# A change to a kernel

A Trainium2 kernel in raw Bass. Each change is traced through the code before it is run; then its result is given, and at the end why.

## The inputs

From the reference program:

~~~python
D_MODEL = 1024
BATCH = 1
SEQ = 1024
DEPTH = 2
DEC_BATCH = 8
DEC_SEQ = 8
PAST_LEN = 1024
PAGE_SIZE = 128
N_HEADS = 16
QK_NOPE = 64
QK_ROPE = 32
V_HEAD = 64
Q_LORA = 512
KV_LORA = 256
ROPE_THETA = 10000.0
ATTN_SCALE = (QK_NOPE + QK_ROPE) ** -0.5
Q_BLOCK = 128
POOL_WINDOWS = (2, 4, 8, 16)
N_GROUPS = 4
GROUP_W = D_MODEL // N_GROUPS
POOL_BUF = 16 - 1
D_FF = 2816
CONV_W = 3
CONV_BUF = CONV_W - 1
N_MIXERS = 2
N_MLA_LAYERS = (DEPTH + 1) // 2
N_POOL_LAYERS = DEPTH // 2
EPS = 1e-6
kernel_name = 'hybrid_mla_pool_convffn_step'
~~~

The reference program's inputs, by name, type and shape:

~~~text
x_prompt: float32 [1, 1024, 1024]
x_sample: float32 [8, 8, 1024]
cache_kv_latent: float32 [1, 80, 128, 256]
cache_k_rope: float32 [1, 80, 128, 32]
state_pool: float32 [1, 8, 15, 1024]
state_conv: float32 [2, 8, 2, 5632]
page_table: int32 [8, 8]
c_prompt: float32 [1, 1024]
c_sample: float32 [8, 1024]
ada_w: float32 [2, 1024, 6144]
ada_b: float32 [2, 6144]
norm_mix_pre: float32 [2, 1024]
norm_mix_post: float32 [2, 1024]
norm_ffn_pre: float32 [2, 1024]
norm_ffn_post: float32 [2, 1024]
mla_w_dq: float32 [1, 1024, 512]
mla_q_norm: float32 [1, 512]
mla_w_uq: float32 [1, 512, 1536]
mla_w_dkv: float32 [1, 1024, 288]
mla_kv_norm: float32 [1, 256]
mla_w_uk: float32 [1, 256, 16, 64]
mla_w_uv: float32 [1, 256, 16, 64]
mla_w_o: float32 [1, 1024, 1024]
pool_w: float32 [1, 4, 256, 256]
pool_scale: float32 [1, 1024]
ffn_w_up: float32 [2, 1024, 5632]
ffn_conv_w: float32 [2, 3, 5632]
ffn_conv_b: float32 [2, 5632]
ffn_w_down: float32 [2, 2816, 1024]
~~~

## The kernel

This version passes the check below. Parts that the changes do not touch are left out, as marked.

~~~python
import numpy as np
import concourse.bass as bass
from concourse import mybir
from contextlib import ExitStack
F32 = mybir.dt.float32
F32R = mybir.dt.float32r
I32 = mybir.dt.int32
ALU = mybir.AluOpType
ACT = mybir.ActivationFunctionType
AX = mybir.AxisListType
P = 128
D_MODEL, SEQ, DEC_B, DEC_S = 1024, 1024, 8, 8
D_FF, CONV_W = 2816, 3
KT = D_MODEL // P
NS = DEC_B * DEC_S
NT = SEQ + NS
# ... lines 17 to 22 left out
SHIFT_MIX, SCALE_MIX, GATE_MIX, SHIFT_FFN, SCALE_FFN, GATE_FFN = range(0, SIX, KT)
# ... lines 24 to 32 left out
class Norm:
    def __init__(self, k, name, src, sq, banks, root):
        self.src, self.sq, self.banks, self.root = src, sq, banks, root
        self.tiles = src.shape[1]
        self.slots = len(sq)
        s = lambda what: k.sem(f"{name}_{what}")
        self.squared, self.added, self.summed = s("squared"), s("added"), s("summed")
        self.logged, self.rooted = s("logged"), s("rooted")
        self.adds = self.tiles.bit_length() - 1
    def bank(self, c):
        return self.banks[min(c, len(self.banks) - 1)][:, 0:CHUNKS[c][1]]
    def act_squares(self, act, c, tiles=None):
        t0, n = CHUNKS[c]
        first, end = tiles or (0, self.tiles)
# ... lines 47 to 73 left out
class Kernel:
    def __init__(self, nc, ctx, io):
        self.nc, self.ctx, self.io, self.sems = nc, ctx, io, []
        self.x = self.sbuf(ctx, "x", [P, KT, NT])
        self.ada = self.sbuf(ctx, "ada", [P, 2, SIX, N_SEQ])
        self.eps = self.sbuf(ctx, "eps", [P, 1])
        self.psum = ctx.enter_context(nc.psum_tensor("psum", [P, 8, 512], F32))
        self.banks = [self.psum[:, i, :] for i in range(8)]
# ... lines 82 to 88 left out
    def sbuf(self, ctx, name, shape, dt=F32):
        return ctx.enter_context(self.nc.sbuf_tensor(name, shape, dt))
    def sem(self, name):
        self.sems.append(self.nc.alloc_semaphore(name=name))
        return self.sems[-1]
# ... lines 94 to 97 left out
def fold_gain(k, dve, layer, which):
    first, one = ((SCALE_MIX, 1.0), (GATE_MIX, 0.0), (SCALE_FFN, 1.0), (GATE_FFN, 0.0))[which]
# ... lines 100 to 117 left out
ODD_W = PAIR_W - QT * P
KV_W = 2 * LT * P
CACHE_W = KV_LORA + LT * PAGE + PAGE
UNITS = QT + LT + 1
# ... lines 122 to 126 left out
def front_stage(k, m):
    nc, io = k.nc, k.io
    ROPE_UNIT = QT + LT
    ADA_SLOTS = 3
    with ExitStack() as own:
# ... lines 132 to 135 left out
        raw = [k.sbuf(own, f"proj_raw{s}", [P, UNITS * P]) for s in range(2)]
        w_hi = k.sbuf(own, "proj_w_hi", [P, KT, UNITS * P], F32R)
        w_lo = k.sbuf(own, "proj_w_lo", [P, KT, UNITS * P], F32R)
# ... lines 139 to 164 left out
        raw_in = [k.sem(f"proj_raw_in{s}") for s in range(2)]
# ... lines 166 to 352 left out
        def _(dve):
# ... lines 354 to 383 left out
            def low(c, kt):
# ... lines 385 to 387 left out
                dve.scalar_tensor_tensor(h_lo[:, kt, o:o + n], scaled[:, kt % 2, 0:n], shift[:, kt, 0:1],
                                         h_hi[:, kt, o:o + n], ALU.add, ALU.subtract).then_inc(e_lo, 1)
# ... lines 390 to 415 left out
            def cq_lo_chunk(c):
                t0, w = CHUNKS[c]
                dve.wait_ge(cq_hi, c + 1)
                dve.tensor_tensor(m.cq_lo[:, :, t0:t0 + w], cq[:, :, t0:t0 + w], m.cq_hi[:, :, t0:t0 + w],
                                  ALU.subtract).then_inc(cq_lo, 1)
# ... lines 421 to 427 left out
            def turn_keys(c):
                t0, w = CHUNKS[c]
                bank = banks[ROPE_UNIT]
                cols = slice(t0, t0 + w)
# ... lines 432 to 436 left out
                dve.tensor_tensor(rot_tmp[64:P, 0:w], bank[0:64, 0:w], ktab[0:64, cols], ALU.mult).then_inc(rot, 1)
                dve.tensor_tensor(m.kr[64:P, cols], bank[64:P, 0:w], ktab[64:P, cols], ALU.mult).then_inc(rot, 1)
                dve.wait_ge(rot, 5 * c + 2)
                dve.tensor_tensor(m.kr[64:P, cols], m.kr[64:P, cols], rot_tmp[64:P, 0:w], ALU.add).then_inc(rot, 1)
# ... lines 441 to 491 left out
        def _(pe):
# ... lines 493 to 546 left out
            def products(c, kt, j):
# ... lines 548 to 550 left out
                first, end = entry_cols(c)
# ... lines 552 to 589 left out
def mla_prompt_stage(k, m):
    nc, io = k.nc, k.io
    STEPS = 2 * QB
    with ExitStack() as own:
        raw = [m.first_pair, k.sbuf(own, "pair_raw1", [P, ODD_W])[:]]
# ... lines 595 to 613 left out
        raw_in = [k.sem(f"pair_raw_in{s}") for s in range(2)]
# ... lines 615 to 623 left out
        o_done = k.sem("o_done")
# ... lines 625 to 631 left out
        KV_FIRST = [("k", 0), ("k", 1), ("v", 0)]
        SLOTS = [[*KV_FIRST, ("r", 0), ("n", 0), ("v", 1), ("r", 1), ("n", 1), ("r", 2), ("n", 2)],
# ... lines 634 to 637 left out
        ROPE_JOBS = NC
# ... lines 639 to 648 left out
        def _(sp):
            def load(i):
                if i >= 2:
                    sp.wait_ge(job_done, jobs_before(i - 1))
                w = ODD_W if i % 2 else PAIR_W
                sp.dma_start(raw[i % 2][:, 0:w], io["pair_w"][i][:, 0:w]).then_inc(raw_in[i % 2], 16)
# ... lines 655 to 704 left out
        def at(i, n, ahead):
            over, m = divmod(n + ahead, STEPS)
            return STEPS * i + n + ahead, i + over, m
# ... lines 708 to 722 left out
        def _(act):
            act.wait_ge(const_in, 32)
            def split(i, s, n):
                act.wait_ge(raw_in[s], n - 16 * (1 - s))
                act.wait_ge(job_done, jobs_before(i))
                act.activation(wq_hi[:, 0:split_w(i)], raw[s][:, KV_W:KV_W + split_w(i)], ACT.Copy).then_inc(wq_hi_ready, 1)
# ... lines 729 to 762 left out
            def first_half(N, i, n):
                s, w, o = n % 2, min(n_blocks(n), 4) * P, turn_at(n)
                act.wait_ge(turned, N + 1)
                wait(act, o_done, PAIRED * i + n // 2)
                act.activation(prob_t[s][:, 0:w], turn_bank[:, o:o + w], ACT.Copy).then_inc(turned_a, 1)
            def copy_late(group):
                if group:
# ... lines 770 to 772 left out
                    act.activation(late_rows[:], late_out, ACT.Copy).then_inc(late_copied, 1)
# ... lines 774 to 785 left out
            act.activation(wq_hi[:], raw[0][:, KV_W:PAIR_W], ACT.Copy).then_inc(wq_hi_ready, 1)
# ... lines 787 to 796 left out
        def _(dve):
            def place_rope(s):
                dve.tensor_copy(keys[s][64:P, 0, :], m.kr[64:P, 0:SEQ])
                dve.tensor_copy(keys[s][0:64, 1, :], m.kr[0:64, 0:SEQ]).then_inc(keys_init, 1)
            place_rope(0)
            dve.wait_ge(const_in, 32)
            def split(i, s):
                dve.wait_ge(wq_hi_ready, i + 1)
                w = split_w(i)
                dve.tensor_tensor(wq_lo[:, 0:w], raw[s][:, KV_W:KV_W + w], wq_hi[:, 0:w], ALU.subtract).then_inc(wq_lo_ready, 1)
            def cross_rope(i, c):
                t0, w = CHUNKS[c]
                number = ROPE_JOBS * (i // 2) + c
                dve.wait_ge(job_a, jobs_before(i) + jobs(i).index(("r", c)) + 1)
                wait(dve, roped, number)
                for dst, src in ((slice(0, 64), slice(64, P)), (slice(64, P), slice(0, 64))):
                    dve.tensor_tensor(by_sin[dst, 0:w], rope[src, t0:t0 + w], rot[src, 1, t0:t0 + w], ALU.mult)                       .then_inc(crossed, 1)
            def place_rope_rows(i, part, s):
# ... lines 815 to 818 left out
                dve.tensor_copy(q[s][to:to + 32, hh, :], rope[src:src + 32, 0:SEQ]).then_inc(rope_placed, 1)
                if i % 2 == 0:
                    for odd in range(2):
                        src = 64 * half + 32 * odd
                        dve.tensor_copy(m.qs[to:to + 32, 2 * (i + odd) + hh, :], rope[src:src + 32, SEQ:NT])                           .then_inc(rope_sampled, 1)
# ... lines 824 to 845 left out
            def second_half(N, i, n):
# ... lines 847 to 850 left out
                wait(dve, o_done, PAIRED * i + n // 2)
                dve.tensor_copy(prob_t[s][:, 512:w], turn_bank[:, 512:w]).then_inc(turned_d, 1)
            def attended(_, i, n):
# ... lines 854 to 856 left out
                dve.wait_ge(o_done, PAIRED * i + 4 * half + 4)
# ... lines 858 to 898 left out
        def _(pool):
            for i in range(0, HP, 2):
                for c in range(NC):
                    t0, w = CHUNKS[c]
                    part = rope[:, t0:t0 + w]
                    number = ROPE_JOBS * (i // 2) + c
                    pool.wait_ge(crossed, 2 * number + 2)
                    pool.tensor_tensor(part, part, rot[:, 0, t0:t0 + w], ALU.mult).then_inc(by_cos, 1)
                    pool.wait_ge(by_cos, number + 1)
                    pool.tensor_tensor(part, part, by_sin[:, 0:w], ALU.add).then_inc(roped, 1)
        @block.tensor
        def _(pe):
# ... lines 911 to 968 left out
            def values(N, i, n, s):
# ... lines 970 to 980 left out
                last.then_inc(o_done, 1)
# ... lines 982 to 1028 left out
def mla_sample_stage(k, m):
    nc, io = k.nc, k.io
    KEYS = PAST + NS
    SLOTS = 4
    with ExitStack() as own:
# ... lines 1034 to 1048 left out
        cache_in = [k.sem(f"cache_in{s}") for s in range(SLOTS)]
# ... lines 1050 to 1052 left out
        s_done, masked, max_done = k.sem("ss_done"), k.sem("smasked"), k.sem("smax_done")
        exp_done, sum_inv, normed = k.sem("sexp_done"), k.sem("ssum_inv"), k.sem("snormed")
        turned, turned_a, turned_d = k.sem("sturned"), k.sem("sturned_a"), k.sem("sturned_d")
# ... lines 1056 to 1069 stand in the diff
        @block.scalar
        def _(act):
            act.wait_ge(ql_done, 1)
            for hh in range(2):
                for t in range(LT):
                    dst = q_lat[:, t].rearrange("p s (a h t) -> p s a h t", h=2, t=DEC_S)[:, :, :, hh, :]
                    src = k.banks[2 * hh + t].rearrange("p (a s t) -> p s a t", s=DEC_B, t=DEC_S)
                    act.activation(dst, src, ACT.Copy).then_inc(ql_out, 1)
            act.wait_ge(new_done, 1)
            act.activation(new_rows[:], new_bank[0:NS, 0:KV_LORA], ACT.Copy).then_inc(new_out, 1)
# ... lines 1080 to 1086 left out
            for b in range(DEC_B):
                act.wait_ge(turned, b + 1)
                wait(act, o_done, b - 1)
                act.activation(prob_t[b % 2][:, 0:512], turn_bank[:, 0:512], ACT.Copy)
                act.activation(prob_t[b % 2][0:NS, PAST:PAST + P], turn_bank[0:NS, PAST:PAST + P], ACT.Copy)\
# ... lines 1092 to 1097 stand in the diff
                   .then_inc(o_out, 1)
        @block.vector
        def _(dve):
            dve.memset(q_rot[:], 0.0).then_inc(zeroed, 1)
            dve.wait_ge(zeroed, 1)
            for hh, r in ((0, slice(64, P)), (1, slice(0, 64))):
# ... lines 1104 to 1130 left out
            for b in range(DEC_B):
                dve.wait_ge(turned, b + 1)
                wait(dve, o_done, b - 1)
                dve.tensor_copy(prob_t[b % 2][:, 512:PAST], turn_bank[:, 512:PAST]).then_inc(turned_d, 1)
# ... lines 1135 to 1140 stand in the diff
        def _(pe):
            for t in range(LT):
                for a in range(HP):
                    for hh in range(2):
                        r = slice(64 * hh, 64 * hh + 64)
# ... lines 1146 to 1148 left out
            for t in range(LT):
                last = pe.transpose(new_bank[0:NS, t * P:(t + 1) * P], m.ckv[:, t, SEQ:NT], k.ident[:])
# ... lines 1151 to 1153 left out
            def score(b):
                s = b % SLOTS
                if b >= 2:
                    pe.wait_ge(cache_in[s], 16 * PAGES * (b // SLOTS + (s >= 2)))
# ... lines 1158 to 1168 left out
                pe.matmul(new, q[LT], m.kr[:, SEQ:NT], start=False, stop=True).then_inc(s_done, 1)
            pe.wait_ge(rot_set, 1)
            score(0)
            for b in range(DEC_B):
# ... lines 1173 to 1190 left out
                last.then_inc(o_done, 1)
            pe.wait_ge(o_out, DEC_B)
# ... lines 1193 to 1199 left out
class Latents:
    def __init__(self, k, ctx):
        self.o = k.x
        self.first_pair = k.x[:, KT - 2:KT, :].rearrange("p k n -> p (k n)")[:, 0:PAIR_W]
        self.ckv = k.sbuf(ctx, "ckv", [P, LT, NT])
        self.kr = k.sbuf(ctx, "kr", [P, NT])
        self.qs = k.sbuf(ctx, "qs", [P, HEADS, NS])
        self.wuk = k.sbuf(ctx, "wuk", [P, HP, KV_LORA])
        self.table = k.sbuf(ctx, "page_table", [1, DEC_B * PAGES], I32)
        self.base = k.nc.sbuf_base
        size = 4 * PAGES * CACHE_W
        self.cache = [k.nc.alloc_sbuf_tensor_at(f"cache{s}", [P, PAGES, CACHE_W], F32, offset=self.base + s * size)
                      for s in range(2)]
        self.wuv = k.nc.alloc_sbuf_tensor_at("wuv", [P, LT, HEADS * V_DIM], F32, offset=self.base + 2 * size)
# ... lines 1214 to 1216 left out
        at = [sp.snap(sp.value_load(self.table[0:1, b * PAGES + j:b * PAGES + j + 1], min_val=0, max_val=N_POOL - 1)
                      * size) for j in range(PAGES)]
        for j in range(PAGES):
            sp.dma_start(dst[:, j, :], pool_rows[bass.ds(at[j], size)].rearrange("(p n) -> p n", p=P)).then_inc(sem, 16)
def mla(k):
    with ExitStack() as own:
        m = Latents(k, own)
        with ExitStack() as latent:
            base = k.nc.sbuf_base
            m.cq_hi = k.sbuf(latent, "cq_hi", [P, QT, NT], F32R)
            m.cq_lo = k.sbuf(latent, "cq_lo", [P, QT, NT], F32R)
            m.x_squares = k.nc.alloc_sbuf_tensor_at("x_squares0", [P, KT, MAXC], F32, offset=base)
            base += 4 * KT * MAXC
            m.room = [k.nc.alloc_sbuf_tensor_at(f"ada_w{s}", [P, KT * LATE_W], F32, offset=base + s * 4 * KT * LATE_W)
                      for s in range(2)]
            front_stage(k, m)
# ... lines 1233 to 1240 stand in the diff
SW = BUF + DEC_S
SAMPLE_AT = SEQ // 2
HALF = (SAMPLE_AT, SAMPLE_AT + NS)
START = (0, SAMPLE_AT)
PIECES = (1, 2)
T = (HALF[0] // 2, HALF[1] // 2)
# ... lines 1247 to 1253 stand in the diff
G, U, D = range(3)
POOL_ORDER = (0, 2, 1, 3)
POOL_BY_POOL = (0, 1)
IN_ORDER = list(range(KT))
BY_GROUP = [g * GT + mo for g in POOL_ORDER for mo in range(GT)]
def width(half, lc):
    return T[half] - NS if half and lc else T[half]
def piece(half, c):
    n = HALF[half] // PIECES[half]
    return slice(c * n, c * n + n)
# ... lines 1264 to 1270 left out
def two_each(first, step=1):
    return [first + step * (i // 2) for i in range(KT)]
def paced(first, each=1):
    ticks = [t for t in range(first, first + 4 * KT) if t % SLOTS]
    whole = [t for t in ticks for _ in range(each)][:2 * KT]
    return [whole[:KT], whole[KT:]]
class Plan:
    def __init__(self, norms, entries=(), windows=None, products=()):
        self.norms, self.entries = norms, entries
        self.windows, self.products = windows, products
AFTER_OUT_A = Plan(
    [("y", IN_ORDER, [[2 * i + 1 for i in range(KT)], [2 * i + 2 for i in range(KT)]], (16, 17),
      [two_each(18), [22] * GT * 2 + [23] * GT * 2], None),
# ... lines 1284 to 1299 stand in the diff
WINDOWS_BY_POOL = [[(0, 48, 51), (1, 52, 57)], [(0, 48, 50), (1, 51, 53)]]
PAST_PUT, KEPT_PUT = 40, 70
SAMPLE_WINDOWS = [(0, 55, 56), (1, 57, 58), (2, 59, 61), (3, 62, 64)]
LAST_A = Plan([("y", IN_ORDER, Y_SQUARES[0], (15, 15), paced(17), None)])
LAST_B = Plan([("y", IN_ORDER, [[0] * KT, [1] * (KT // 2) + [3] * (KT // 2)], (1, 3), [[3] * KT, [5] * KT], (4, 5, 5))])
LAST_SUM_AT = 11
# ... lines 1306 to 1321 stand in the diff
        self.state = sb("state", [P, 2 * PAIRS, 18])
        self.carry = sb("carry", [P, 2 * PAIRS, 2])
        self.sq = sb("sq", [P, 2, T[1]])
        self.stat = sb("stat", [P, 2, 2, T[1]])
        self.scaled = sb("scaled", [P, 2, T[1]])
        self.ones = sb("ones", [P, 1])
        self.ls = sb("ls", [P, KT])
        self.head = sb("head", [P, len(WINDOWS), BUF])
        self.scaled_s = self.sq[:].rearrange("p a n -> p (a n)")[:, 0:KT * NS].rearrange("p (k t) -> p k t", k=KT)
        sem = lambda name: k.sem("t_" + name)
        self.raw_in = [sem(f"raw_in{i}") for i in range(2)]
# ... lines 1333 to 1336 left out
        self.lo_ready = sem("lo_ready")
        self.o_hi_ready, self.o_lo_ready = sem("o_hi_ready"), sem("o_lo_ready")
# ... lines 1339 to 1350 left out
        self.window_d, self.window_p, self.window_f = sem("window_d"), sem("window_p"), sem("window_f")
# ... lines 1352 to 1371 left out
class PoolRoom:
    def __init__(self, t, half):
        room = t.rooms[half]
        self.span = BUF + SAMPLE_AT
        n = GT * self.span
        sums = [room[:, i * n:(i + 1) * n].rearrange("p (k n) -> p k n", k=GT) for i in range(4)]
        self.sums_d, self.sums_p = sums[0:2], sums[2:4]
        at = 4 * n
        self.w = room[:, at:at + KT * GT * P].rearrange("p (k n) -> p k n", k=KT)
        at += KT * GT * P
        if half:
            n = KT * DEC_B * SW
            self.hs = room[:, at:at + n].rearrange("p (k s n) -> p k s n", k=KT, s=DEC_B)
            at += n
            packed = room[:, 2 * GT * self.span:2 * GT * self.span + KT * N_SEQ * BUF]
            self.past = packed[:, 0:KT * DEC_B * BUF].rearrange("p (k s n) -> p k s n", k=KT, s=DEC_B)
            self.kept = packed.rearrange("p (k s n) -> p k s n", k=KT, s=N_SEQ)
            self.tail = room[:, at:at + KT * BUF].rearrange("p (k n) -> p k n", k=KT)
            at += KT * BUF
            n = GT * DEC_B * SW
            self.sums_s = [room[:, at + i * n:at + (i + 1) * n].rearrange("p (k s n) -> p k s n", k=GT, s=DEC_B)
                           for i in range(2)]
# ... lines 1394 to 1397 left out
class Chain:
    def __init__(self, k, t, half, host, layer, gates, entries, plan, by_pool, earlier=None):
        self.k, self.t, self.half, self.host, self.plan, self.earlier = k, t, half, host, plan, earlier
        self.T = T[half]
        part = lambda l, first: k.ada[:, l, first:first + KT, :]
        self.gates = [part(l, first) for l, first in gates]
        self.scales = [part(l, first) for l, first, _ in entries]
        self.shifts = [part(l, first) for l, _, first in entries]
        self.by_pool = by_pool
        self.by_dve = [kt for kt in range(KT) if kt not in by_pool]
        base = lambda name: earlier.after[name] if earlier else 0
        names = ("ring", "norm", "exit", "exit_s", "entry", "entry_s", "low", "low_s", "by_dve", "by_pool",
                 "window_d", "window_p", "window_f", "product", "pool")
        self.at = {name: base(name) for name in names}
        exits = len(gates)
        ffn = sum(kind == "ffn" for kind, _, _ in plan.entries)
        own = {"ring": 2 * (KT - 1) * len(plan.norms), "norm": 2 * len(plan.norms), "exit": exits,
               "exit_s": exits * half, "entry": len(entries), "entry_s": len(entries) * half,
               "low": 2 * KT * ffn, "low_s": ffn * half, "by_dve": 2 * exits * len(self.by_dve),
               "by_pool": 2 * exits * len(by_pool)}
        if plan.windows:
            self.room = PoolRoom(t, half)
            of = lambda by: sum(window_ops(half, g) for g in range(len(WINDOWS)) if (g in POOL_BY_POOL) == by)
            own |= {"window_d": of(False), "window_p": of(True) + half * sum(doublings(g) for g in range(4)),
                    "window_f": len(POOL_BY_POOL) + half * len(WINDOWS),
                    "product": 2 * len(WINDOWS), "pool": 1}
        self.after = {name: self.at[name] + own.get(name, 0) for name in names}
        self.ring = {}
        for tick in range(TICKS):
            for n, lc, i, _ in self.squares(tick):
                if i:
                    self.ring[n, lc, i] = self.at["ring"] + len(self.ring)
# ... lines 1430 to 1436 left out
        for n, (_, _, _, at, _, _) in enumerate(self.plan.norms):
# ... lines 1438 to 1457 left out
        for n, (_, _, _, _, ticks, at) in enumerate(self.plan.norms):
# ... lines 1459 to 1471 left out
        for f, (kind, _, at) in enumerate(self.plan.entries):
# ... lines 1473 to 1475 left out
        for v, at in enumerate(self.plan.products):
# ... lines 1477 to 1497 left out
        if kt in self.by_pool:
# ... lines 1499 to 1505 left out
    def finished(self, eng):
        t = self.t
        eng.wait_ge(t.gated, 2 * KT * self.after["exit"])
        if self.by_pool:
            eng.wait_ge(t.x_by_pool, self.after["by_pool"])
        if self.plan.entries:
            eng.wait_ge(t.low, self.after["low"])
            if self.half:
                eng.wait_ge(t.low_s, self.after["low_s"])
    def room_free(self, eng):
        eng.wait_ge(self.t.up_done[U], before(PAIRS * self.host))
    def act(self, act, tick):
# ... lines 1518 to 1529 left out
        for n, lc, i, kt in self.squares(tick):
# ... lines 1531 to 1546 left out
        for f, kind, lc, kt in self.entered(tick - 1):
# ... lines 1548 to 1566 left out
        for f, kind in self.closed(tick, 3):
# ... lines 1568 to 1573 left out
            act.activation(dst, by_seq(t.scaled_s), ACT.Copy).then_inc(t.put_s, 1)
        if self.plan.windows and self.half and tick == PAST_PUT:
            act.wait_ge(t.past_in, 16)
            act.activation(self.room.hs[:, :, :, 0:BUF], self.room.past, ACT.Copy).then_inc(t.past_put, 1)
        if self.plan.windows and self.half and tick == KEPT_PUT:
            act.wait_ge(t.window_f, self.after["window_f"])
            act.wait_ge(t.put_s, self.at["entry_s"] + 1)
            act.activation(self.room.kept[:, :, 1:, :], self.room.hs[:, :, :, DEC_S:], ACT.Copy)
            act.activation(self.room.kept[:, :, 0, :], self.room.tail, ACT.Copy).then_inc(t.kept_put, 1)
# ... lines 1583 to 1589 left out
    def dve(self, dve, tick):
# ... lines 1591 to 1594 left out
        for f, kind, lc, kt in self.entered(tick):
# ... lines 1596 to 1607 left out
        for f, lc, kt in lows:
# ... lines 1609 to 1621 left out
        for f, kind in self.closed(tick, 4):
            if kind == "ffn":
                dve.wait_ge(t.put_s, self.at["entry_s"] + f + 1)
                dve.tensor_tensor(t.h[1][:, 1, :, SAMPLE_AT:], t.scaled_s, t.h[1][:, 0, :, SAMPLE_AT:],
                                  ALU.subtract).then_inc(t.low_s, 1)
# ... lines 1627 to 1647 left out
        for n, e, lc, kt in self.applied(tick):
# ... lines 1649 to 1669 left out
    def dve_low(self, dve, f, lc, kt):
# ... lines 1671 to 1673 left out
        dve.scalar_tensor_tensor(t.h_tile(self.half, 1, lc, kt), t.scaled[:, i % 2, 0:width(self.half, lc)],
                                 self.shifts[f][:, kt, 0:1], t.h_tile(self.half, 0, lc, kt),
                                 ALU.add, ALU.subtract).then_inc(t.low, 1)
# ... lines 1677 to 1685 left out
    def dve_finals(self, dve, tick):
        t, W = self.t, self.room.span
        lo = BUF if self.half else 2 * BUF
        for g, _, at in WINDOWS_BY_POOL[self.half]:
            if at == tick:
# ... lines 1691 to 1693 left out
                dve.scalar_tensor_tensor(h, total, 1.0 / WINDOWS[g], h, ALU.mult, ALU.subtract).then_inc(t.window_f, 1)
        for g, _, at in SAMPLE_WINDOWS[:len(WINDOWS) * self.half]:
            if at == tick:
# ... lines 1697 to 1703 left out
                done.then_inc(t.window_f, 1)
# ... lines 1705 to 1714 left out
    def dve_window(self, dve, g, step):
# ... lines 1716 to 1739 left out
        dve.scalar_tensor_tensor(h[:, :, lo:W], total[:, :, lo:W], 1.0 / WINDOWS[g], h[:, :, lo:W],
                                 ALU.mult, ALU.subtract).then_inc(t.window_d, 1)
    def pool(self, pool, tick):
        k, t = self.k, self.t
        for n, lc, i, kt in self.squares(tick):
# ... lines 1745 to 1752 left out
        for n, e, lc, kt in self.applied(tick):
# ... lines 1754 to 1765 left out
    def pool_window(self, pool, g, step):
# ... lines 1767 to 1772 left out
        if step == 0:
# ... lines 1774 to 1776 left out
            if g:
                pool.wait_ge(t.window_f, self.at["window_f"] + POOL_BY_POOL.index(g))
# ... lines 1779 to 1782 left out
        elif step == n:
            pool.tensor_tensor(total[:, :, BUF:lo], total[:, :, BUF:lo],
                               t.head[:, g].unsqueeze(1).to_broadcast([P, GT, BUF]), ALU.mult).then_inc(t.window_p, 1)
# ... lines 1786 to 1788 left out
    def pool_sample_window(self, pool, g, step):
        t, sums = self.t, self.room.sums_s
        hs = self.room.hs[:, g * GT:(g + 1) * GT]
        if step == 0:
            pool.wait_ge(t.put_s, self.at["entry_s"] + 1)
            if g:
                pool.wait_ge(t.window_f, self.at["window_f"] + len(POOL_BY_POOL) + g)
# ... lines 1796 to 1800 left out
    def pe(self, pe, tick):
        t = self.t
        for n, lc in self.sums(tick):
# ... lines 1804 to 1807 left out
            if n >= 2:
                pe.wait_ge(t.pool_evac, 2 * self.after["product"])
            pe.matmul(t.stat_bank[lc][:, 0:self.T], t.ones[:].to_broadcast([P, P]), self.stat(n, lc), start=True, stop=True).then_inc(t.summed, 1)
        for v, g, lc in self.products(tick):
            v += self.at["product"]
            of = lambda by: [x for x in range(g + 1) if (x in POOL_BY_POOL) == by]
            if g in POOL_BY_POOL:
                pe.wait_ge(t.window_f, self.at["window_f"] + len(of(True)))
# ... lines 1816 to 1822 stand in the diff
            for mo in range(GT):
                for i in range(GT):
                    last = pe.matmul(t.pool_bank[mo][:, 0:self.T], self.room.w[:, g * GT + i, mo * P:(mo + 1) * P],
                                     t.y[self.half][:, g * GT + i, BUF + lc * self.T:BUF + lc * self.T + self.T],
                                     start=i == 0, stop=i == GT - 1)
                last.then_inc(t.pool_done, 1)
def tail_stage(k):
    nc, io = k.nc, k.io
    with ExitStack() as own:
        t = Tail(k, own)
        mix, ffn = (GATE_MIX, GATE_FFN)
        every = list(range(KT))
        ffn_in = lambda l: (l, SCALE_FFN, SHIFT_FFN)
        chains = []
        for half, host, plan, gates, entries, by_pool in (
                (0, -1, AFTER_OUT_A, [(0, mix)], [ffn_in(0)], every[0::2]),
                (1, 0, AFTER_OUT_B, [(0, mix)], [ffn_in(0)], every),
                (0, 1, BETWEEN[0], [(0, ffn), (1, mix)], [(1, SCALE_MIX, SHIFT_MIX), ffn_in(1)], every),
                (1, 2, BETWEEN[1], [(0, ffn), (1, mix)], [(1, SCALE_MIX, SHIFT_MIX), ffn_in(1)], every),
# ... lines 1842 to 1848 stand in the diff
        number = {what: o for o, what in enumerate(order)}
        def slot(s, n):
            if s == "out":
                return (n + 1) % 3
            return G if s == D and n == N_PAIRS - 2 else s
        def unit(s, n):
            if s == "out":
                return io["wo"][n % KT]
# ... lines 1857 to 1881 left out
        def down_bank(r):
            if r < LAST_DOWN:
                return t.down_bank[r % 2]
            return [*t.down_bank, *t.up_bank[G]][(r - LAST_DOWN) % 4]
        block = own.enter_context(nc.Block())
# ... lines 1887 to 1894 stand in the diff
            def keep_state(layer):
                for s in (G, U):
# ... lines 1897 to 1903 stand in the diff
                chain.room_free(sp)
                sp.dma_start(chain.room.w, io["pool_w"]).then_inc(t.pool_w_in, 16)
                if chain.half:
# ... lines 1907 to 1909 left out
                sp.dma_start(io["pool_out"], chain.room.kept).then_inc(t.pool_out, 16)
            def give_x(chain, lc, first=0, end=KT):
                t0, w = START[chain.half] + lc * chain.T, chain.T
# ... lines 1913 to 1920 stand in the diff
                    sp.dma_start(t.head[:], io["pool_head"]).then_inc(t.const_in, 16)
                if o == 3:
# ... lines 1923 to 1927 left out
            for n in range(N_PAIRS):
                load(number[U, n])
# ... lines 1930 to 1956 left out
        def _(pool):
            pool.memset(t.y[0][:, :, 0:BUF], 0.0).then_inc(t.zeroed, 1)
# ... lines 1959 to 1965 left out
            for tick in range(SLOTS):
                chains[5].pool(pool, tick)
        def out_bank(j, c):
            half = j // KT
            cols = piece(half, c)
# ... lines 1971 to 1977 stand in the diff
            elif s == D:
                if n == 0:
                    act.wait_ge(t.out_done, out_before(OUT_UNITS))
                elif n == N_PAIRS - 2:
                    act.wait_ge(t.up_done[G], before(N_PAIRS))
                else:
                    act.wait_ge(t.down_done, 4 * before(min(n, N_PAIRS - 2)))
            elif n == 0:
                act.wait_ge(t.out_done, out_before(OUT_UNITS - 1 + s))
            else:
                act.wait_ge(t.up_done[s], before(n))
            act.activation(t.w_hi[slot(s, n)][:], t.raw[o % 2][:], ACT.Copy).then_inc(t.hi_ready, 1)
        def up_bank(s, n, c):
            return t.up_bank[s][c if half_of(n) else n % PAIRS % 2]
        def evacuate(act, s, n, c):
            q, p = divmod(n, PAIRS)
            layer, half = divmod(q, 2)
            m, cols = 2 * p + s, piece(half, c)
# ... lines 1996 to 2024 left out
        def silu(act, n):
            act.wait_ge(t.conv_step[G], conv_steps(G, n + 1))
            gate = t.conv[G][:, 0:HALF[half_of(n)]]
            act.activation(gate, gate, ACT.Silu).then_inc(t.silu_done, 1)
        def put_g(act, n, c):
            cols = piece(half_of(n), c)
# ... lines 2031 to 2035 left out
                else:
                    act.wait_ge(t.down_done, 4 * before(unit + 1))
# ... lines 2038 to 2053 stand in the diff
                half, kt = divmod(j, KT)
                for lc in range(2):
                    chains[0].act(act, 2 * j + lc)
                    if lc < PIECES[half]:
                        cols = piece(half, lc)
                        act.wait_ge(t.out_done, out_before(j) + lc + 1)
                        act.activation(t.y[half][:, kt, BUF + cols.start:BUF + cols.stop],
                                       out_bank(j, lc), ACT.Copy).then_inc(t.out_evac, 1)
                if j + 3 < OUT_UNITS:
# ... lines 2063 to 2105 left out
        def split_lo(dve, s, n):
            o = number[s, n]
            dve.wait_ge(t.hi_ready, o + 1)
            i = slot(s, n)
            dve.tensor_tensor(t.w_lo[i][:], t.raw[o % 2][:], t.w_hi[i][:], ALU.subtract).then_inc(t.lo_ready, 1)
        def convolve(dve, s, n, lc):
# ... lines 2112 to 2114 left out
            cols = piece(half, lc)
            first, last = (0, SAMPLE_AT) if s == G else (cols.start, min(cols.stop, SAMPLE_AT))
            u, conv = t.u[s], t.conv[s]
# ... lines 2118 to 2133 left out
        def multiply(dve, n, lc):
            cols = piece(half_of(n), lc)
# ... lines 2136 to 2139 left out
        def split_g(dve, n, lc):
            cols = piece(half_of(n), lc)
# ... lines 2142 to 2144 left out
        def accumulate(dve, r):
            m, c, kt = down_tile(r)
            q, p = divmod(m, PAIRS)
            cols = piece(q % 2, c)
            y, out = t.y[q % 2][:, kt, BUF + cols.start:BUF + cols.stop], down_bank(r)[:, 0:cols.stop - cols.start]
            dve.wait_ge(t.down_done, r + 1)
            if p < 2:
                if chains[q].by_pool:
                    dve.wait_ge(t.x_by_pool, chains[q].after["by_pool"])
                dve.tensor_copy(y, out).then_inc(t.acc_done, 1)
            else:
                dve.tensor_tensor(y, out, y, ALU.add).then_inc(t.acc_done, 1)
# ... lines 2157 to 2173 stand in the diff
                chains[0].dve(dve, 2 * j)
                chains[0].dve(dve, 2 * j + 1)
                if j + 3 < OUT_UNITS:
                    split_lo(dve, "out", j + 3)
                elif j + 2 == OUT_UNITS:
                    split_lo(dve, G, 0)
# ... lines 2180 to 2253 left out
            for tick in range(SLOTS):
                chains[5].dve(dve, tick)
        @block.tensor
        def _(pe):
# ... lines 2258 to 2264 stand in the diff
                    pe.wait_ge(t.out_evac, KT - 4 + 2 * (j % 2) + c + 1)
# ... lines 2266 to 2273 stand in the diff
                    pe.matmul(bank, t.w_hi[slot("out", j)][:, o], lo, start=False, stop=False)
                    last = pe.matmul(bank, t.w_lo[slot("out", j)][:, o], hi, start=False, stop=kt == KT - 1)
                last.then_inc(t.out_done, 1)
            def down(r):
                m, c, kt = down_tile(r)
                first = m - m % 2
                i = slot(D, m)
                cols = piece(half_of(m), c)
                bank = down_bank(r)[:, 0:cols.stop - cols.start]
                pe.wait_ge(t.lo_ready, number[D, m] + 1)
                pe.wait_ge(t.g_lo_ready, before(first + 1) + c + 1)
                if r >= LAST_DOWN + 4:
                    pe.wait_ge(t.acc_done, r - 3)
                elif r >= LAST_DOWN + 2:
                    pe.wait_ge(t.evac[G], before(N_PAIRS))
# ... lines 2289 to 2297 left out
            def bank_free(s, n, c):
                half, p = half_of(n), n % PAIRS
                if n < 2:
                    pe.wait_ge(t.out_evac, out_before(OUT_UNITS - 2 + s) + n + 1)
# ... lines 2302 to 2307 left out
            def up(s, n, c):
                q, p = divmod(n, PAIRS)
                half = q % 2
                cols = piece(half, c)
# ... lines 2312 to 2314 left out
                pe.wait_ge(t.lo_ready, number[s, n] + 1)
                bank_free(s, n, c)
                for kt in range(KT):
# ... lines 2318 to 2320 left out
                    if p == 0 and s == G:
                        pe.wait_ge(t.low, chains[q].after["low"] - 2 * KT + KT * (c if half else 1) + kt + 1)
                        if half and c and kt == 0:
                            pe.wait_ge(t.low_s, chains[q].after["low_s"])
# ... lines 2325 to 2362 left out
    kt = w.shape[0] // P
    return w.reshape(kt, P, w.shape[1] // P, P).transpose(2, 1, 0, 3).reshape(-1, P, kt * P)
def rotation():
    half = ROPE // 2
# ... lines 2367 to 2466 left out
def kernel(**inputs):
# ... lines 2468 to 2472 left out
    io = {n[3:]: nc.dram_tensor(n, list(v.shape), mybir.dt.from_np(v.dtype), kind="ExternalInput").ap()
          for n, v in arrays.items()}
    for n, shape in OUTPUTS.items():
        io[n] = nc.dram_tensor(f"out_{n}", shape, F32, kind="ExternalOutput").ap()
# ... lines 2477 to 2482 left out
    conv = out["conv_out"]
# ... lines 2484 to 2492 left out
~~~

## The check

Each version is built for the chip and then run in the instruction-level simulator with its race detector on. The run must end, and the outputs must be finite and agree with the reference within bounds. A version can fail by a data race, a semaphore race, a deadlock, NaN or inf, wrong values, a read of memory that it has not written, or a refusal by the build. The simulator fills memory that was never written with NaN and refuses most reads of bytes that still belong to an earlier tile.

## Change 1, to the kernel above

~~~diff
--- before.py
+++ after.py
@@ -1056,14 +1056,24 @@
         o_done, o_out = k.sem("so_done"), k.sem("so_out")
         final, final_out = k.sem("s_final"), k.sem("s_final_out")
         folded = k.sem("late_folded")
+        first = k.first_out
+        first_in = [k.sem(f"first_raw_in{s}") for s in range(2)]
+        first_hi, first_lo, first_o_hi = k.sem("first_w_hi"), k.sem("first_w_lo"), k.sem("first_o_hi")
         block = own.enter_context(nc.Block())
         @block.sync
         def _(sp):
             sp.dma_start(smask[:], io["smask"]).then_inc(smask_in, 16)
             for b in range(2, DEC_B):
+                if b == SLOTS:
+                    sp.dma_start(first.raw[0][:], io["wo"][0]).then_inc(first_in[0], 16)
+                    sp.dma_start(first.raw[1][:], io["wo"][2]).then_inc(first_in[1], 16)
                 if b >= SLOTS:
                     sp.wait_ge(o_done, b - SLOTS + 1)
                 m.load_cache(sp, io, b, cache[b % SLOTS], cache_in[b % SLOTS])
+            sp.wait_ge(first_lo, 1)
+            sp.dma_start(first.raw[0][:], io["wo"][1]).then_inc(first_in[0], 16)
+            sp.wait_ge(first_in[0], 32)
+            sp.wait_ge(first_in[1], 16)
         def wait(eng, sem, value):
             if value > 0:
                 eng.wait_ge(sem, value)
@@ -1092,6 +1102,12 @@
                    .then_inc(turned_a, 1)
                 if b + 1 < DEC_B:
                     exps(b + 1)
+                if b == SLOTS - 1:
+                    act.wait_ge(first_in[0], 16)
+                    act.activation(first.w_hi[:], first.raw[0][:], ACT.Copy).then_inc(first_hi, 1)
+                for kt in first.SPLIT_AT.get(b, ()):
+                    act.wait_ge(o_done, DEC_B - 2)
+                    act.activation(first.h[:, 0, kt, :], m.o[:, kt, 0:SEQ // 2], ACT.Copy).then_inc(first_o_hi, 1)
                 act.wait_ge(o_done, b + 1)
                 act.activation(o_lat_t[:, :, :, b * DEC_S:(b + 1) * DEC_S],
                                o_bank[:, 0:LT * P].rearrange("p (l h t) -> p l h t", h=HEADS, t=DEC_S), ACT.Copy)\
@@ -1135,6 +1151,13 @@
                 if b + 1 < DEC_B:
                     maxes(b + 1)
                     normalise(b + 1)
+                if b == SLOTS - 1:
+                    dve.wait_ge(first_hi, 1)
+                    dve.tensor_tensor(first.w_lo[:], first.raw[0][:], first.w_hi[:], ALU.subtract).then_inc(first_lo, 1)
+                for kt in first.SPLIT_AT.get(b, ()):
+                    dve.wait_ge(o_done, DEC_B - 2)
+                    dve.wait_ge(first_o_hi, kt + 1)
+                    dve.tensor_tensor(first.h[:, 1, kt, :], m.o[:, kt, 0:SEQ // 2], first.h[:, 0, kt, :], ALU.subtract)
             dve.wait_ge(final, 1)
             dve.tensor_copy(m.o[:, :, SEQ:NT], o_bank.rearrange("p (a n) -> p a n", n=NS)).then_inc(final_out, 1)
         @block.tensor
@@ -1233,8 +1256,19 @@
             k.stage_done()
             mla_prompt_stage(k, m)
             k.stage_done()
+        k.first_out = FirstOut(k, m)
         mla_sample_stage(k, m)
         k.stage_done()
+class FirstOut:
+    TOP = 224 * 1024 - 64 - 4 * 4 * D_MODEL
+    SPLIT_AT = {DEC_B - 2: range(0, 5), DEC_B - 1: range(5, KT)}
+    def __init__(self, k, m):
+        at = lambda name, shape, dt, offset: k.nc.alloc_sbuf_tensor_at("out_" + name, shape, dt, offset=offset)
+        self.h_base = m.base
+        self.h = at("h0", [P, 2, KT, SEQ // 2], F32R, m.base)
+        self.raw = [at(f"raw{i}", [P, D_MODEL], F32, self.TOP + i * 4 * D_MODEL) for i in range(2)]
+        self.w_hi = at("w_hi", [P, D_MODEL], F32R, self.TOP + 2 * 4 * D_MODEL)
+        self.w_lo = at("w_lo", [P, D_MODEL], F32R, self.TOP + 3 * 4 * D_MODEL)
 WINDOWS = (2, 4, 8, 16)
 BUF = max(WINDOWS) - 1
 GT = KT // len(WINDOWS)
@@ -1247,7 +1281,7 @@
 N_PAIRS = 4 * PAIRS
 SLOTS = 6
 TICKS = SLOTS * PAIRS
-SLOT_AT = ((2, 4, 6, 8, 10, 12), (4, 9, 13, 17, 21, 25))
+SLOT_AT = ((2, 6, 8, 10, 12, 14), (4, 9, 13, 17, 21, 25))
 DOWN_AT = (((10, 11, 13, 15), (4, 5, 6, 7, 10, 11, 13, 14)), ((11, 16, 21, 26), (8, 11, 14, 17, 20, 23, 26, 29)))
 OUT_TICKS = 4 * KT
 OUT_UNITS = 2 * KT
@@ -1284,16 +1318,16 @@
      ("x", IN_ORDER, [[20, 20, 21, 21, 21, 22, 22, 22], [22, 23, 23, 23, 24, 24, 24, 24]], (23, 25), None, None)],
     [("ffn", [two_each(24), two_each(27)], None)])
 AFTER_OUT_B = Plan(
-    [("y", IN_ORDER, [two_each(1), two_each(5)], (9, 9), paced(11), (12, 18, 24)),
-     ("x", IN_ORDER, [[t + 2 for t in paced(11)[0]], [25, 25] + list(range(26, 32))], (33, 33), None, None)],
+    [("y", IN_ORDER, [two_each(1), two_each(5)], (9, 12), paced(11), (14, 18, 24)),
+     ("x", IN_ORDER, [[t + 2 for t in paced(11)[0]], [25, 25] + list(range(26, 32))], (33, 35), None, None)],
     [("ffn", paced(35), (36, 42, 48, 49, 54))])
 Y_SQUARES = ([[4, 5, 6, 6, 10, 11, 12, 12], [5, 6, 7, 7, 11, 12, 13, 13]],
              [[2, 3, 4, 5, 8, 9, 10, 11], [6, 7, 7, 9, 12, 13, 13, 14]])
 BETWEEN = [Plan(
-    [("y", IN_ORDER, Y_SQUARES[half], (15, 15), paced(17), (18, 24, 30)),
-     ("x", IN_ORDER, [[t + 2 for t in paced(17)[0]], [31, 31] + list(range(32, 38))], (39, 39), None, None),
-     ("y", BY_GROUP, [two_each(65, 4), two_each(67, 4)], (81, 81), paced(83), (84, 90, 96)),
-     ("x", IN_ORDER, [[t + 2 for t in paced(83)[0]], [97, 97] + list(range(98, 104))], (105, 105), None, None)],
+    [("y", IN_ORDER, Y_SQUARES[half], (15, 15 + 2 * half), paced(17), (18, 24, 30)),
+     ("x", IN_ORDER, [[t + 2 for t in paced(17)[0]], [31, 31] + list(range(32, 38))], (39, 39 + 2 * half), None, None),
+     ("y", BY_GROUP, [two_each(65, 4), two_each(67, 4)], (81, 81 + 2 * half), paced(83), (84, 90, 96)),
+     ("x", IN_ORDER, [[t + 2 for t in paced(83)[0]], [97, 97] + list(range(98, 104))], (105, 105 + 2 * half), None, None)],
     [("pool", paced(41, 2), (51, 52, 53, 54, 54)),
      ("ffn", paced(107), (108, 114, 120, 121, 126))],
      54, range(63, 79, 2)) for half in range(2)]
@@ -1306,16 +1340,19 @@
 class Tail:
     def __init__(self, k, own):
         sb = lambda name, shape, dt=F32: k.sbuf(own, "t_" + name, shape, dt)
+        y0 = sb("y0", [P, KT, BUF + HALF[0]])
+        self.u = [sb(f"u{s}", [P, 2 + HALF[1] + 2 * DEC_B]) for s in range(2)]
+        self.conv = [sb(f"conv{s}", [P, HALF[1]]) for s in range(2)]
+        first = k.first_out
+        sb("gap", [P, (first.h_base - k.nc.sbuf_base) // 4])
         self.h = [sb(f"h{i}", [P, 2, KT, HALF[i]], F32R) for i in range(2)]
         base = k.nc.sbuf_base - 4 * 2 * KT * NT
         self.rooms = [k.nc.alloc_sbuf_tensor_at(f"t_rooms{i}", [P, 2 * KT * HALF[i]], F32,
                                                 offset=base + 4 * 2 * KT * START[i]) for i in range(2)]
-        self.y = [sb(f"y{i}", [P, KT, BUF + HALF[i]]) for i in range(2)]
-        self.raw = [sb(f"raw{i}", [P, D_MODEL]) for i in range(2)]
-        self.w_hi = [sb(f"w_hi{i}", [P, D_MODEL], F32R) for i in range(3)]
-        self.w_lo = [sb(f"w_lo{i}", [P, D_MODEL], F32R) for i in range(3)]
-        self.u = [sb(f"u{s}", [P, 2 + HALF[1] + 2 * DEC_B]) for s in range(2)]
-        self.conv = [sb(f"conv{s}", [P, HALF[1]]) for s in range(2)]
+        self.y = [y0, sb("y1", [P, KT, BUF + HALF[1]])]
+        self.raw = first.raw
+        self.w_hi = [first.w_hi if i == 1 else sb(f"w_hi{i}", [P, D_MODEL], F32R) for i in range(3)]
+        self.w_lo = [first.w_lo if i == 1 else sb(f"w_lo{i}", [P, D_MODEL], F32R) for i in range(3)]
         self.g_hi = sb("g_hi", [P, 3, HALF[1]], F32R)
         self.g_lo = sb("g_lo", [P, 3, HALF[1]], F32R)
         self.taps = sb("taps", [P, 2, 2 * PAIRS, 4])
@@ -1816,7 +1853,7 @@
             else:
                 pe.wait_ge(t.window_d, self.at["window_d"] + sum(window_ops(self.half, x) for x in of(False)))
             if self.half and lc:
-                pe.wait_ge(t.window_f, self.after["window_f"])
+                pe.wait_ge(t.window_f, self.at["window_f"] + len(POOL_BY_POOL) + g + 1)
             pe.wait_ge(t.pool_w_in, 16 * (self.half + 1))
             if v:
                 pe.wait_ge(t.pool_evac, 2 * v)
@@ -1842,7 +1879,7 @@
                 (0, 3, LAST_A, [(1, ffn)], [], every),
                 (1, 4, LAST_B, [(1, ffn)], [], every)):
             chains.append(Chain(k, t, half, host, 0, gates, entries, plan, by_pool, chains[-1] if chains else None))
-        order = [("out", j) for j in range(OUT_UNITS)] + [(G, 0)]
+        order = [("out", j) for j in range(1, OUT_UNITS)] + [(G, 0)]
         for n in range(N_PAIRS):
             order += [(U, n)] + ([(G, n + 1)] if n + 1 < N_PAIRS else []) + ([(D, n - 1)] if n else [])
         order += [(D, N_PAIRS - 1)]
@@ -1887,8 +1924,7 @@
         @block.sync
         def _(sp):
             def load(o):
-                if o >= 2:
-                    sp.wait_ge(t.lo_ready, o - 1)
+                sp.wait_ge(t.lo_ready, o - 1)
                 sp.dma_start(t.raw[o % 2][:], unit(*order[o])).then_inc(t.raw_in[o % 2], 16)
             def conv_state(layer):
                 sp.dma_start(t.state[:], io["conv_state"][:, layer]).then_inc(t.state_in, 16)
@@ -1897,7 +1933,8 @@
                     sp.wait_ge(t.evac[s], before(2 * PAIRS * (layer + 1)))
                 sp.dma_start(io["conv_out"][:, layer], t.state[:]).then_inc(t.state_out, 16)
             def take_x(half):
-                sp.wait_ge(t.o_lo_ready, KT * (half + 1))
+                if half:
+                    sp.wait_ge(t.o_lo_ready, KT)
                 cols = slice(START[half], START[half] + HALF[half])
                 sp.dma_start(k.x[:, :, cols], io["x"][:, :, cols]).then_inc(t.x_in[half], 16)
             def take_pool(chain):
@@ -1913,8 +1950,9 @@
                 chain.x_ready(sp, 0, lc, end - 1)
                 chain.x_ready(sp, 0, lc, end - 2)
                 sp.dma_start(io["x_out"][:, first:end, t0:t0 + w], k.x[:, first:end, t0:t0 + w]).then_inc(t.x_out, 16)
-            for o in range(OUT_UNITS + 1):
-                load(o)
+            for o in range(OUT_UNITS):
+                if o >= 2:
+                    load(o)
                 if o == 1:
                     sp.dma_start(t.taps[:], io["taps"]).then_inc(t.const_in, 16)
                     sp.dma_start(t.ls[:], io["pool_scale"]).then_inc(t.const_in, 16)
@@ -1971,7 +2009,8 @@
             return t.out_bank[2 * (j % 2) + c if half else j % 4][:, 0:cols.stop - cols.start]
         def split_hi(act, s, n):
             o = number[s, n]
-            act.wait_ge(t.raw_in[o % 2], 16 * (o // 2 + 1))
+            if o >= 2:
+                act.wait_ge(t.raw_in[o % 2], 16 * (o // 2))
             if s == "out":
                 if n >= 3:
                     act.wait_ge(t.out_done, out_before(n - 2))
@@ -2038,16 +2077,10 @@
             act.activation(t.g_hi[:, n % 3, cols], t.conv[G][:, cols], ACT.Copy).then_inc(t.g_hi_ready, 1)
         @block.scalar
         def _(act):
-            def split_o(half):
-                for kt in range(KT):
-                    cols = slice(START[half], START[half] + HALF[half])
-                    act.activation(t.h[half][:, 0, kt, :], k.x[:, kt, cols], ACT.Copy).then_inc(t.o_hi_ready, 1)
-                    if half == 0 and kt == 0:
-                        split_hi(act, "out", 0)
-            split_o(0)
             split_hi(act, "out", 1)
             split_hi(act, "out", 2)
-            split_o(1)
+            for kt in range(KT):
+                act.activation(t.h[1][:, 0, kt, :], k.x[:, kt, START[1]:NT], ACT.Copy).then_inc(t.o_hi_ready, 1)
             act.wait_ge(t.const_in, 48)
             act.wait_ge(t.zeroed, 1)
             for j in range(OUT_UNITS):
@@ -2157,17 +2190,12 @@
         @block.vector
         def _(dve):
             dve.memset(t.ones[:], 1.0).then_inc(t.ones_set, 1)
-            for half in range(2):
-                for kt in range(KT):
-                    cols = slice(START[half], START[half] + HALF[half])
-                    dve.wait_ge(t.o_hi_ready, KT * half + kt + 1)
-                    dve.tensor_tensor(t.h[half][:, 1, kt, :], k.x[:, kt, cols], t.h[half][:, 0, kt, :], ALU.subtract)\
-                       .then_inc(t.o_lo_ready, 1)
-                    if half == 0 and kt == 0:
-                        split_lo(dve, "out", 0)
-                if half == 0:
-                    split_lo(dve, "out", 1)
-                    split_lo(dve, "out", 2)
+            split_lo(dve, "out", 1)
+            split_lo(dve, "out", 2)
+            for kt in range(KT):
+                dve.wait_ge(t.o_hi_ready, kt + 1)
+                dve.tensor_tensor(t.h[1][:, 1, kt, :], k.x[:, kt, START[1]:NT], t.h[1][:, 0, kt, :], ALU.subtract)\
+                   .then_inc(t.o_lo_ready, 1)
             dve.wait_ge(t.const_in, 48)
             dve.wait_ge(t.zeroed, 1)
             for j in range(OUT_UNITS):
@@ -2258,7 +2286,8 @@
             def out_unit(j, c):
                 half = j // KT
                 cols, bank = piece(half, c), out_bank(j, c)
-                pe.wait_ge(t.lo_ready, number["out", j] + 1)
+                if j:
+                    pe.wait_ge(t.lo_ready, number["out", j] + 1)
                 if j >= KT + 2:
                     pe.wait_ge(t.out_evac, out_before(j - 2) + c + 1)
                 elif j >= KT:
@@ -2266,8 +2295,8 @@
                 elif j >= 4:
                     pe.wait_ge(t.out_evac, j - 3)
                 for kt in range(KT):
-                    if j % KT == 0 and c == 0:
-                        pe.wait_ge(t.o_lo_ready, KT * half + kt + 1)
+                    if j == KT and c == 0:
+                        pe.wait_ge(t.o_lo_ready, kt + 1)
                     hi, lo = t.h[half][:, 0, kt, cols], t.h[half][:, 1, kt, cols]
                     o = slice(kt * P, kt * P + P)
                     pe.matmul(bank, t.w_hi[slot("out", j)][:, o], hi, start=kt == 0, stop=False)
~~~

### Trace

1. Hunks in order.
 - Sample stage: new semaphores `first_in`, `first_hi`, `first_lo`, `first_o_hi`; SP loads `wo[0]`, `wo[2]`, then `wo[1]`. ACT and DVE split `wo[0]` at b=3 and `m.o` columns 0:512 at b=6 and b=7.
 - `FirstOut`: `h0` at `m.base`; `raw0`, `raw1`, `w_hi`, `w_lo` at `TOP`.
 - `SLOT_AT`, `AFTER_OUT_B`, `BETWEEN`: later ticks.
 - `Tail`: `y0`, `u`, `conv` first, then a `gap` tensor, then `h`; `raw` and slot 1 of the weights come from `FirstOut`.
 - Product wait on `window_f` lowered.
 - `order` starts at ("out", 1); `load`, `raw_in`, `take_x`, `split_hi`, `split_lo`, `out_unit` are renumbered.

2. SP in the sample stage. Could ACT at b=3 wait for ever on `first_in[0]`? The two DMAs are issued on entering b=4, before `sp.wait_ge(o_done, 1)`, and trips 2 and 3 have no such wait. ACT waits for 16. The reload of `raw[0]` follows `sp.wait_ge(first_lo, 1)`, which DVE raises on finishing its read; DVE's own wait on `first_hi` covers ACT's read. The DMA page of the Trainium skill says only the full 16 means the data has landed. Each in-flight load of `raw` here has its own semaphore, and SP waits for 32 and 16 before the stage ends. No early count can pass.

3. ACT and DVE at b=3. DVE runs `maxes(4)` and `normalise(4)` before waiting on `first_hi`; ACT runs `exps(4)` before raising it. ACT does not wait for `first_lo`. No cycle appears.

4. Does `h0` overwrite live cache? PAGES=8 and CACHE_W=256+256+128=640, so one cache is 4·8·640=20480 B. `h0` is 4·2·8·512=32768 B from `m.base`: all of cache 0 and 12288 B of cache 1. Those slots serve b=0,4 and b=1,5. Both engines wait for `o_done` at 6, so values of b=0..5 are finished. SP does not reload slots 0 and 1 after b=5. `o_done` 6 needs probabilities of b=5, which ACT copied one trip earlier. The trip counts are kt 0..4 at b=6 and 5..7 at b=7; DVE waits for `first_o_hi` kt+1, so 1..8. This is closed by the wait for `DEC_B - 2`. The DVE result has no increment of its own; its ordering to the tail rests on the stage boundary, whose lines are left out.

5. Tail numbering. `order[0]` is ("out",1) in `raw[0]`, which holds `wo[1]`; `order[1]` is ("out",2) in `raw[1]`, which holds `wo[2]`. `load(2)` waits for `lo_ready` 1 and raises `raw_in[0]` to 16; `split_hi` at o=2 waits for 16·1, at o=3 also 16 on the other semaphore. The last printed first-loop trip is o=15, which is (G,0). Unit 0 uses slot (0+1)%3=1, the slot supplied by `FirstOut`. Unit 3 reuses slot 1 after the `out_done` of unit 0 (`out_before(1)`). Indices agree.

6. `take_x(0)` loses its wait. The half-0 columns of `k.x` are read only by the splits of the earlier stage, so the stage boundary covers them. Half 1 waits for `o_lo_ready` 8, and PE at j=8 waits for kt+1. Counts match eight increments.

7. The product wait. With half=1 and lc=1, `window_f` first gets the two pool groups (ticks 51, 53), then samples g=0..3 at 56, 58, 61, 64. Group g is ready at base+2+g+1, exactly the new value. All these increments come from DVE in that order. Closed by the tick table.

8. Plan ticks. `paced(11)` gives lc 0 the eight ticks 11,13,14,15,16,17,19,20 and lc 1 ticks from 21, after the new sum at 12. In `BETWEEN[1]`, sums move to 17, 41, 83, 107 for lc 1, still before the second half of `paced(17)`, which begins at 27. Most of the tick bodies are left out; nothing printed contradicts them.

9. The top buffers. `TOP` is 229376−64−16384=212928; four 4096 B tensors end at 229312. Does the tail stack reach 212928? `x` 34816 and `ada` 3456 plus small items, 25600 of latents room, `h` 69632, `y1` 18912, four weight tiles 16384, `g_hi` and `g_lo` 13824, and the rest near 14400 give about 197000. There is over 15 KiB of margin. Whether the top 16 KiB is reserved by the builder depends on left-out construction lines.

10. The `gap` size: is `first.h_base - k.nc.sbuf_base` non-negative? `m.base` is taken right after `Latents` allocates `ckv` 2·1088·4=8704, `kr` 4352, `qs` 16·64·4=4096, `wuk` 8·256·4=8192 and `table` 64·4=256, together 25600 B above the kernel's permanent tensors. `mla` allocates nothing before `Latents`. The tail allocates `y0` 8·(15+512)·4=16864, two `u` of (2+576+16)·4=2376, so 4752, and two `conv` of 576·4=2304, so 4608: together 26224 B above the same permanent tensors.

11. The difference is 25600−26224=−624 B, so `sb("gap", [P, -156])`. Any rounding of `u` to a coarser unit only makes it more negative. Could something larger sit below `Latents` and be gone by the tail? The printed permanent tensors `x`, `ada`, `eps` belong to the kernel's own `ctx` and show no such release. On the printed arithmetic the allocation has a negative free dimension. Were it accepted, `h[0]` would start 624 B before the end of `conv[1]`, which the convolution writes while `h[0]` feeds the matmuls.

12. Weighing. Waits, numbering and cache reuse close. The `gap` tensor is met first, at build time on every schedule, with no legal size on the printed figures. The remaining doubt is a left-out allocation of at least 624 B under `Latents` only, in which case the carefully renumbered waits would carry the version through. The forecast is a refusal by the build.

Verdict before the run: the build refuses it (chance of passing: 42 in 100).

### Result

The version read memory that it had not written, or went out of bounds.

~~~text
RuntimeError: Attempt to read data for sbuf tensor t_h0 (id: 84) accessed memory that's potentially conflicting with
  - out_h0_7748 (line 1266, 
~~~

## Trying a fix

The message, cut after its first entry, names two handles: `t_h0` (id 84) is read, and `out_h0_7748`, created at line 1266, conflicts. In the sample stage ACT and DVE write `FirstOut.h`. `Tail` then allocates a second tensor, `sb(f"h{i}", ...)`, over those bytes, and `out_unit(0, c)` reads through it without a write, since the change removed `split_o(0)` and its DVE partner. The bytes still belong to `out_h0`. The repair must read through `first.h` and keep its space reserved. By the printed sizes the tail also places 26224 bytes before `first.h_base`, only 25600 away: a gap of -624. The build did not refuse it, so a left-out line likely matters, but moving `conv` above `h` leaves 21616 bytes and a gap of 3984.

~~~diff
--- before.py
+++ after.py
@@ -1343,12 +1343,13 @@
         y0 = sb("y0", [P, KT, BUF + HALF[0]])
         self.u = [sb(f"u{s}", [P, 2 + HALF[1] + 2 * DEC_B]) for s in range(2)]
-        self.conv = [sb(f"conv{s}", [P, HALF[1]]) for s in range(2)]
         first = k.first_out
         sb("gap", [P, (first.h_base - k.nc.sbuf_base) // 4])
-        self.h = [sb(f"h{i}", [P, 2, KT, HALF[i]], F32R) for i in range(2)]
+        sb("h0_space", [P, 2 * KT * HALF[0]])
+        self.h = [first.h, sb("h1", [P, 2, KT, HALF[1]], F32R)]
         base = k.nc.sbuf_base - 4 * 2 * KT * NT
         self.rooms = [k.nc.alloc_sbuf_tensor_at(f"t_rooms{i}", [P, 2 * KT * HALF[i]], F32,
                                                 offset=base + 4 * 2 * KT * START[i]) for i in range(2)]
         self.y = [y0, sb("y1", [P, KT, BUF + HALF[1]])]
+        self.conv = [sb(f"conv{s}", [P, HALF[1]]) for s in range(2)]
         self.raw = first.raw
         self.w_hi = [first.w_hi if i == 1 else sb(f"w_hi{i}", [P, D_MODEL], F32R) for i in range(3)]
~~~

Unit 0 now reads the handle that wrote the halves, with the same shape and dtype; `raw` and weight slot 1 already share theirs. The reserved 32768 bytes keep `h1` and the rooms in place. Moving `conv` costs up to 4608 bytes below `TOP`, against the margin of about 15 KiB in the trace, which rests partly on left-out allocations. Those and a later fault in the new ticks or lowered waits, not reached so far, are the main risks. Chance of passing: 77 in 100.

The patched version failed with a data race.

~~~text
RaceCondition: Single-core race (core 0)
WRITE(t_head) without proper synchronization with prior op READ(out_raw0_7749) which is Activation instruction #546, but this WRITE is only synchronized with Activation instructions through #545. The current op is SDMA packets on HWDGE queue of SP (qSPDynamicHW) engines 0,1,2,3,4,5,6,7,8,9,10,11,12,13,14,15 (#149 on engine 0).
Prior Instruction I-10600 : ACT Activation out=[dt.float32r@t_w_hi2_set:[[1024, 128], [1, 1024]]] in=[dt.float32@out_raw0_7749_set:[[1024, 128], [1, 1024]], 0, 1, 0] func=ActivationFunctionType.Copy  update:S[t_hi_ready]++1
Current Instruction I-9136 :  SP DMACopy out=[dt.float32@t_head_set:[[60, 128], [1, 60]]] in=[dt.float32@in_pool_head_set:[[60, 128], [1, 60]]] queue=qSPDynamicHW mode=Copy oob_is_err=True cce_op=AluOpType.bypass single_packet=False ant_dge_precooked=True  update:S[t_const_in]+=16
~~~

### A second try, on top of the first

The first fault is gone: nothing reads through `t_h0` now. The first patch fell short on space: it moved both `conv` tensors, 4608 bytes, above `h`. Activation #546 reads `out_raw0_7749` for `t_w_hi2`; the SP DMA then writes `t_head`, synchronized only through #545. These are different data, so only overlapping bytes explain the race: `t_head` crosses `TOP`, 212928. The loads of `taps` and `ls` go out just before it and are not reported, and `ls` lies directly below `head`, whose row is 4*15*4 = 240 bytes. The overshoot is therefore likely at most 240 bytes. A repair must lower the upper stack yet keep the gap positive. Moving only `conv1` recovers 2304 bytes above and leaves a gap of 25600-16864-4752-2304 = 1680.

~~~diff
--- before.py
+++ after.py
@@ -1343,4 +1343,5 @@
         y0 = sb("y0", [P, KT, BUF + HALF[0]])
         self.u = [sb(f"u{s}", [P, 2 + HALF[1] + 2 * DEC_B]) for s in range(2)]
+        self.conv = [sb("conv0", [P, HALF[1]])]
         first = k.first_out
         sb("gap", [P, (first.h_base - k.nc.sbuf_base) // 4])
@@ -1351,5 +1352,5 @@
                                                 offset=base + 4 * 2 * KT * START[i]) for i in range(2)]
         self.y = [y0, sb("y1", [P, KT, BUF + HALF[1]])]
-        self.conv = [sb(f"conv{s}", [P, HALF[1]]) for s in range(2)]
+        self.conv.append(sb("conv1", [P, HALF[1]]))
         self.raw = first.raw
         self.w_hi = [first.w_hi if i == 1 else sb(f"w_hi{i}", [P, D_MODEL], F32R) for i in range(3)]
~~~

The upper stack falls by 2304 bytes against an overshoot of at most 240, so `head` should end about 2 KiB below `TOP`, and the gap stays positive by the printed sizes. The estimate fails only if a left-out allocation follows `head`. `conv` keeps its order and shapes, and `h[0]` stays on `first.h`. The remaining risk is the later ticks and the lowered `window_f` wait, which the runs may not have reached. Chance of passing: 82 in 100.

The patched version passed the check.

The pass confirms that sharing `first.h` and reserving its bytes satisfies the check; the patched version was not run on a chip. If `gap` already aligned the tensors, the handle change only quiets the check. Moving `conv1` rests on a guess at left-out lines.

"fails only if a left-out allocation follows `head`" is too strong: the estimate also rests on reading the unreported `taps` and `ls` loads as no overlap.

## Why change 1 failed

The deciding rule is in the check's statement: most reads of bytes that still belong to an earlier tile are refused, and this one was. Before the change the tail's half-0 splits wrote `t.h[0]` under its own name. If `gap` aligns the two tensors, as the design intends, and `conv[1]` does not reach into them, a chip reads the right values, so probably only the checker objects (not run on a chip).

The race after the first try has another rule: a DMA write must be ordered after the last read of the bytes it replaces. The loads of constants have no such wait, so they are safe only while the tensors they fill lie clear of the top buffers. The first try's move broke that.

The trace in hindsight. Step 12 went wrong. It forecast a refusal by the build from the 25600 B and 26224 B of step 10 and the difference in step 11. It also held that a left-out allocation under `Latents` would let the version through; the read through `t_h0` is refused even with a gap of legal size. The failing version got past the build with its `gap` line as it stood. The sums hold on the printed sizes; what was assumed is that no other allocation counts and that the builder refuses such a shape. Neither try settles whether the size is really negative, since both also moved a `conv` tensor.

The missed place is the handle. Step 4 follows writes into `first.h`, and step 5 notes that slot 1 comes from `FirstOut`, but no step asks who writes `t.h[0]`. The same hunk showed the contrast: `self.raw = first.raw` and `first.w_hi if i == 1` pass the object on, while `h` gets a fresh `sb`.

Step 9's margin of over 15 KiB is false: moving 4608 B above `h` was enough to cross `TOP`, so less than that was free. Left-out allocations likely fill part of the difference. The first try relied on that margin.

Step 8 is also loose: the second half of `paced(17)` bounds only the sum at 17, not those at 41, 83 and 107. Step 7 misreads one tick: for half 1, `WINDOWS_BY_POOL` puts the finals of the two pool groups at 50 and 53, not 51 and 53. The order of the increments, and so its conclusion, is unchanged.

To carry over. When a change moves a buffer's producer into an earlier stage and overlays a newly allocated tensor on the same address, check that the consumer reads through the very tensor the producer wrote. An equal address does not satisfy this simulator. Before a repair moves anything toward a buffer at a fixed address, count the space with the left-out allocations in mind.
